# A change to a kernel

A Trainium2 kernel in Tile for eight cores. Each change is traced through the code before it is run; then its result is given, and at the end why.

## The reference

~~~python
import jax, jax.numpy as jnp
from jax import lax
import numpy as np
D_MODEL = 1024
BATCH = 1
SEQ = 1024
DEPTH = 1
CHUNK = 128
GM_GROUPS = 8
GM_WIDTH = 512
GM_GROUP_DIM = GM_WIDTH // GM_GROUPS
N_HEADS = 8
N_KV_HEADS = 2
HEAD_DIM = 64
Q_PER_KV = N_HEADS // N_KV_HEADS
Q_WIDTH = N_HEADS * HEAD_DIM
KV_WIDTH = N_KV_HEADS * HEAD_DIM
WINDOW = 128
BLOCK = 128
N_BRANCH = 2
D_FF = ((-(-8 * D_MODEL // 3) + 255) // 256) * 256
IN_WIDTH = 2 * GM_WIDTH + Q_WIDTH + 2 * KV_WIDTH + N_BRANCH * D_MODEL
N_MOD = 6
EPS = 1e-6
NEG_INF = -1e30
kernel_name = "hybrid_gmlp_swa_alibi_adaln_encoder"
def rmsnorm(x, gain):
    xf = x.astype(jnp.float32)
    y = xf * lax.rsqrt(jnp.mean(xf * xf, axis=-1, keepdims=True) + EPS)
    return (y * gain.astype(jnp.float32)).astype(x.dtype)
def alibi_slopes():
    h = jnp.arange(1, N_HEADS + 1, dtype=jnp.float32)
    return jnp.exp2(-8.0 * h / N_HEADS)
def gmlp_branch(u, v, v_gain, w_s, b_s):
    b, s, _ = u.shape
    u = jax.nn.gelu(u)
    v = rmsnorm(jax.nn.gelu(v), v_gain)
    v = v.reshape(b, s // CHUNK, CHUNK, GM_GROUPS, GM_GROUP_DIM)
    mixed = jnp.einsum('gts,bnsgc->bntgc', w_s, v) + b_s.T[None, None, :, :, None]
    return u * mixed.reshape(b, s, GM_WIDTH)
def window_attention_branch(q, k, v, q_gain, k_gain, sink):
    b, s, _ = q.shape
    nb = s // BLOCK
    q = rmsnorm(q.reshape(b, s, N_HEADS, HEAD_DIM), q_gain)
    k = rmsnorm(k.reshape(b, s, N_KV_HEADS, HEAD_DIM), k_gain)
    v = v.reshape(b, s, N_KV_HEADS, HEAD_DIM)
    qb = q.reshape(b, nb, BLOCK, N_KV_HEADS, Q_PER_KV, HEAD_DIM)
    def band(t):
        tp = jnp.pad(t, ((0, 0), (BLOCK, BLOCK), (0, 0), (0, 0)))
        tp = tp.reshape(b, nb + 2, BLOCK, N_KV_HEADS, HEAD_DIM)
        return jnp.concatenate([tp[:, :-2], tp[:, 1:-1], tp[:, 2:]], axis=2)
    kb, vb = band(k), band(v)
    logits = jnp.einsum('bnqkgd,bnskd->bnkgqs', qb, kb).astype(jnp.float32) * (HEAD_DIM ** -0.5)
    qi = jnp.arange(BLOCK)[:, None]
    kj = jnp.arange(3 * BLOCK)[None, :]
    dist = jnp.abs(kj - BLOCK - qi)
    kpos = jnp.arange(nb)[:, None] * BLOCK - BLOCK + jnp.arange(3 * BLOCK)[None, :]
    valid = (dist <= WINDOW)[None] & ((kpos >= 0) & (kpos < s))[:, None, :]
    slopes = alibi_slopes().reshape(N_KV_HEADS, Q_PER_KV)
    bias = -slopes[:, :, None, None] * dist.astype(jnp.float32)[None, None]
    logits = jnp.where(valid[None, :, None, None], logits + bias[None, None], NEG_INF)
    sink_logit = jnp.broadcast_to(
        sink.astype(jnp.float32).reshape(1, 1, N_KV_HEADS, Q_PER_KV, 1, 1),
        logits.shape[:-1] + (1,))
    probs = jax.nn.softmax(jnp.concatenate([logits, sink_logit], axis=-1), axis=-1)[..., :-1]
    out = jnp.einsum('bnkgqs,bnskd->bnqkgd', probs.astype(vb.dtype), vb)
    return out.reshape(b, s, Q_WIDTH)
def hybrid_layer(x, c, w_ada, b_ada, norm1_g, w_in, gm_v_g, gm_w_s, gm_b_s,
                 q_norm_g, k_norm_g, attn_sink, w_a, w_b, w_o, norm2_g,
                 w_ffn_in, w_ffn_out):
    mod = jax.nn.silu(c) @ w_ada + b_ada
    sh1, sc1, gt1, sh2, sc2, gt2 = jnp.split(mod[:, None, :], N_MOD, axis=-1)
    h = rmsnorm(x, norm1_g) * (1.0 + sc1) + sh1
    z = h @ w_in
    cuts = np.cumsum([GM_WIDTH, GM_WIDTH, Q_WIDTH, KV_WIDTH, KV_WIDTH, D_MODEL]).tolist()
    u, v, q, k, va, gate_a, gate_b = jnp.split(z, cuts, axis=-1)
    a_out = gmlp_branch(u, v, gm_v_g, gm_w_s, gm_b_s) @ w_a
    b_out = window_attention_branch(q, k, va, q_norm_g, k_norm_g, attn_sink) @ w_b
    merged = jax.nn.sigmoid(gate_a) * a_out + jax.nn.sigmoid(gate_b) * b_out
    x = x + gt1 * (merged @ w_o)
    h2 = rmsnorm(x, norm2_g) * (1.0 + sc2) + sh2
    f_gate, f_up = jnp.split(h2 @ w_ffn_in, 2, axis=-1)
    x = x + gt2 * ((jax.nn.silu(f_gate) * f_up) @ w_ffn_out)
    return x
def setup_float32(seed: int = 0) -> dict:
    key = jax.random.key(0)
    ks = jax.random.split(key, 20)
    f32 = jnp.float32
    def nrm(k, shape, scale):
        return jax.random.normal(k, shape, f32) * scale
    def gain(k, shape):
        return 1.0 + 0.02 * jax.random.normal(k, shape, f32)
    L, D = DEPTH, D_MODEL
    return {
        "x": nrm(ks[0], (BATCH, SEQ, D), 1.0),
        "c": nrm(ks[1], (BATCH, D), 1.0),
        "w_ada": nrm(ks[2], (L, D, N_MOD * D), 0.5 * D ** -0.5),
        "b_ada": nrm(ks[3], (L, N_MOD * D), 0.02),
        "norm1_g": gain(ks[4], (L, D)),
        "w_in": nrm(ks[5], (L, D, IN_WIDTH), D ** -0.5),
        "gm_v_g": gain(ks[6], (L, GM_WIDTH)),
        "gm_w_s": nrm(ks[7], (L, GM_GROUPS, CHUNK, CHUNK), CHUNK ** -0.5),
        "gm_b_s": gain(ks[8], (L, GM_GROUPS, CHUNK)),
        "q_norm_g": gain(ks[9], (L, HEAD_DIM)),
        "k_norm_g": gain(ks[10], (L, HEAD_DIM)),
        "attn_sink": nrm(ks[11], (L, N_HEADS), 0.5),
        "w_a": nrm(ks[12], (L, GM_WIDTH, D), GM_WIDTH ** -0.5),
        "w_b": nrm(ks[13], (L, Q_WIDTH, D), Q_WIDTH ** -0.5),
        "w_o": nrm(ks[14], (L, D, D), D ** -0.5),
        "norm2_g": gain(ks[15], (L, D)),
        "w_ffn_in": nrm(ks[16], (L, D, 2 * D_FF), D ** -0.5),
        "w_ffn_out": nrm(ks[17], (L, D_FF, D), D_FF ** -0.5),
    }
def reference_float32(x, c, w_ada, b_ada, norm1_g, w_in, gm_v_g, gm_w_s, gm_b_s,
              q_norm_g, k_norm_g, attn_sink, w_a, w_b, w_o, norm2_g,
              w_ffn_in, w_ffn_out):
    for l in range(DEPTH):
        x = hybrid_layer(x, c, w_ada[l], b_ada[l], norm1_g[l], w_in[l], gm_v_g[l],
                         gm_w_s[l], gm_b_s[l], q_norm_g[l], k_norm_g[l], attn_sink[l],
                         w_a[l], w_b[l], w_o[l], norm2_g[l], w_ffn_in[l], w_ffn_out[l])
    return x
_drawn_inputs = setup_float32
def setup_float32(seed=0):
    import zlib
    import numpy as np
    out = dict(_drawn_inputs(seed))
    spreads = {}
    factors = {'b_ada': 2.792,
     'norm1_g': 8.0,
     'gm_v_g': 8.0,
     'gm_b_s': 8.0,
     'q_norm_g': 8.0,
     'k_norm_g': 8.0,
     'attn_sink': 8.0,
     'norm2_g': 8.0}
    for name, (base, spread) in spreads.items():
        noise = np.random.default_rng([zlib.crc32(name.encode()), seed]).standard_normal(out[name].shape)
        drawn = base * np.exp(spread * noise) if base else spread * noise
        out[name] = __import__('jax').numpy.asarray(drawn.astype(out[name].dtype))
    for name, factor in factors.items():
        out[name] = (out[name] * factor).astype(out[name].dtype)
    return out
def setup_inputs():
    return {k: jnp.asarray(v).astype(jnp.bfloat16) for k, v in setup_float32(0).items()}
def reference(**inputs):
    out = reference_float32(**{k: v.astype(jnp.float32) for k, v in inputs.items()})
    return jax.tree.map(lambda v: v.astype(jnp.bfloat16), out)
~~~

## The kernel

This version passes the check below.

~~~python
import numpy as np
import ml_dtypes
import concourse.bass as bass
import concourse.tile as tile
from concourse import mybir
from concourse.masks import make_identity
from concourse.replica_groups import logical_to_physical_core_id as l2p
from concourse.libnrt import get_dma_mask_from_physical, CoreAddress
F32 = mybir.dt.float32
BF = mybir.dt.bfloat16
ALU = mybir.AluOpType
AF = mybir.ActivationFunctionType
ET = mybir.EngineType
MUL, ADD, MIN, POW = ALU.mult, ALU.add, ALU.min, ALU.pow
EPS = 1e-6
NFT = 11
PIECES = ((0, 0, 256), (0, 256, 256), (1, 0, 256), (1, 256, 256))
def input_shard_spec():
    return {
        "x": (None, ("core_a", "core_b"), None),
        "c": (None, ("core_a", "core_b", "hbm")),
        "w_ada": (None, ("core_a", "core_b", "hbm"), None),
        "gm_v_g": (None, "hbm"),
        "gm_w_s": (None, "hbm", None, None),
        "gm_b_s": (None, "hbm", None),
        "attn_sink": (None, "hbm"),
        "w_a": (None, None, "hbm"),
        "w_b": (None, None, "hbm"),
        "w_o": (None, "hbm", None),
        "w_ffn_out": (None, "hbm", None),
    }
def route(arm, dst_rank):
    base = arm.logical - arm.logical % 8
    to = l2p(base + dst_rank, arm.node_id_4)
    a = CoreAddress.from_physical(to)
    return dict(pid=a.pnc, routing_id=a.rid, dma_engine_mask=get_dma_mask_from_physical(arm.pa.phys, to))
def bias_table():
    tab = np.zeros((8, 128, 768), np.float32)
    for b in range(8):
        p0 = b - b % 2
        sc = 1.0 if b % 2 == 0 else 1.0 / 16
        q = np.arange(128)[:, None]
        s = np.arange(128)[None, :]
        for i in range(2):
            for kk in range(3):
                kb, qb = p0 - 1 + i + kk, p0 + i
                dist = np.abs(kb * 128 + s - qb * 128 - q)
                ok = (dist <= 128) & (0 <= kb < 8)
                tab[b, :, i * 384 + kk * 128:i * 384 + kk * 128 + 128] = np.where(ok, dist * sc, 1e30)
    return tab.reshape(1024, 768).astype(ml_dtypes.bfloat16)
def kernel(tc, ins, outs):
    nc = tc.nc
    V, S, G, PE, SP = nc.vector, nc.scalar, nc.gpsimd, nc.tensor, nc.sync
    out = outs[0]
    tab = nc.inline_tensor(bias_table(), name="bias_base")
    loads = []
    def after(d, other):
        tc.add_manual_dep(d.ins, other.ins.name, mybir.DependencyInfo(mybir.DependencyClass.Sync, mybir.DependencyReason.DATA), reason="queue depth")
    def load(dst, src, depth=3, dep=None):
        d = SP.dma_start(out=dst, in_=src)
        if dep is not None:
            after(d, dep)
        elif depth and len(loads) >= depth:
            after(d, loads[-depth])
        loads.append(d)
        return d
    def small(dst, src):
        SP.dma_start(out=dst, in_=src)
    with tc.sbuf_pool(name="sb", bufs=1) as sb, tc.sbuf_pool(name="wk", bufs=2) as wk, \
            tc.psum_pool(name="ps", bufs=8) as pp, \
            tc.manual_schedule(engines={ET.PE, ET.DVE, ET.Activation, ET.Pool, ET.SP}):
        def T(name, shape, dt=BF, on=None):
            return sb.tile(shape, dt, name=name, tag=on or name)
        def bank(shape, dt=F32):
            return pp.tile(shape, dt, name="bank", tag="bank")
        cs = T("cs", [128, 1]); ada1 = T("ada1", [128, 2048]); ada2 = T("ada2", [128, 4096])
        xs = T("xs", [128, 2, 1024])
        wqkv = T("wqkv", [128, 8, 384]); wv = T("wv", [128, 8, 256]); wu = T("wu", [128, 8, 256])
        wga = T("wga", [128, 8, 512]); wgb = T("wgb", [128, 8, 512])
        ws = T("ws", [128, 4, 128]); wsT = T("wsT", [128, 4, 128])
        base = T("base", [128, 768]); bias = T("bias", [128, 4, 768])
        wa = T("wa", [128, 4, 512]); wb = T("wb", [128, 4, 512]); wo = T("wo", [128, 4, 1024])
        wfi = [T(f"wfi{c}", [128, 2, 8, 512]) for c in range(2)]
        wfos = []
        pack = T("pack", [66, 128]); sink = T("sink", [128, 4]); vgain = T("vgain", [128, 256])
        bsb = T("bsb", [128, 2, 128])
        all1 = T("all1", [128, 8, 16], F32); all2 = T("all2", [128, 8, 32], F32)
        kv = T("kv", [128, 4, 192])
        svx = T("svx", [128, 2], F32); svr = T("svr", [128, 2], F32)
        ina = T("ina", [128, 2, 2, 128]); inb = T("inb", [128, 2, 2, 128])
        inar = T("inar", [128, 2, 2, 128]); inbr = T("inbr", [128, 2, 2, 128])
        prx = T("prx", [128, 2, 8, 128])
        erx = T("erx", [128, 2, 512])
        gat = [T(f"gat{q}", [128, 8, n]) for q, (blk, c0, n) in enumerate(PIECES)]
        xT = T("xT", [128, 2, 8, 128]); hT = T("hT", [128, 8, 256])
        w_ada = ins["w_ada"][0]
        small(xs[:, 0, :], ins["x"][0, 0:128, :])
        small(cs[:], ins["c"][0, :].unsqueeze(1))
        S.dma_start(out=ada1[:], in_=w_ada[:, 0:2048])
        small(xs[:, 1, :], ins["x"][0, 128:256, :])
        rows = [(pack[0:48, :], ins["b_ada"][0, :].rearrange("(k p) -> k p", p=128))]
        for i, nm in enumerate(("norm1_g", "norm2_g")):
            rows.append((pack[48 + 8 * i:56 + 8 * i, :], ins[nm][0, :].rearrange("(k p) -> k p", p=128)))
        for i, nm in enumerate(("q_norm_g", "k_norm_g")):
            rows.append((pack[64 + i:65 + i, :].rearrange("p (d n) -> p d n", d=2), ins[nm][0:1, :].unsqueeze(1).to_broadcast([1, 2, 64])))
        rows.append((sink[:], ins["attn_sink"][0, :].partition_broadcast(128)))
        pid = SP.partition_id()
        h = pid % 2
        warm = T("warm", [128, 512])
        V.memset(warm[:], 0.0)
        ones = T("ones", [128, 1])
        V.memset(ones[:], 1.0)
        onesf = T("onesf", [128, 128], F32)
        V.memset(onesf[:], 1.0)
        oneb = T("oneb", [128, 128])
        V.memset(oneb[:], 1.0)
        nhalf = T("nhalf", [128, 12], F32)
        V.memset(nhalf[:], -0.5)
        idf = T("idf", [128, 128], F32); idb = T("idb", [128, 128])
        make_identity(nc, idf[:])
        V.tensor_copy(idb[:], idf[:])
        tiny = T("tiny", [128, 1], F32)
        S.activation(tiny[:], nhalf[:, 0:1], AF.Gelu_apprx_tanh)
        wt = bank([128, 512])
        def heat(n):
            for _ in range(n):
                PE.matmul(wt[:], warm[:, 0:128], warm[:], start=True, stop=True)
        heat(8)
        with tc.collective(replica_groups=[list(range(8))], sems=20,
                           shared_outs=[t[:] for t in (all1, all2, svr, inar, inbr, prx, erx, *gat)] + [kv[:, 0, :], kv[:, 3, :]]) as cc:
            sem = list(cc.sems)
            hp = G.partition_id() % 2
            nsem = [0]
            def newsem():
                nsem[0] += 1
                return sem[nsem[0] - 1]
            def p2p(*pairs, wait=True):
                ss = [newsem() for _ in pairs]
                for arm in tc.SwitchCoreId([ET.Pool], n=128):
                    for (dst, src), s in zip(pairs, ss):
                        cc.remote_dma(dst, src, remote_sem=s, **route(arm, arm.logical % 8 ^ 1))
                def got():
                    for (dst, src), s in zip(pairs, ss):
                        cc.wait_inc(s, 16, acquire=[dst])
                return got() if wait else got
            def hops(arm, src_rank):
                return bin(get_dma_mask_from_physical(l2p(arm.logical - arm.logical % 8 + src_rank, arm.node_id_4), arm.pa.phys)).count("1")
            th = T("th", [128, 1], F32); thc = T("thc", [128, 1], F32); cb = T("cb", [128, 1])
            S.activation(th[:], cs[:], AF.Tanh, scale=0.5)
            for dst, src in rows:
                S.dma_start(out=dst, in_=src)
            V.tensor_scalar(thc[:], th[:], 0.5, 0.5, MUL, ADD)
            V.tensor_tensor(cb[:], thc[:], cs[:], MUL)
            xh = T("xh", [128, 2, 1024])
            ss = T("ssx", [128, 2, 2], F32); sm = T("smx", [128, 2], F32); rs = T("rsx", [128, 2], F32)
            def sumsq(i):
                S.activation(xh[:, i, 0:512], xs[:, i, 0:512], AF.Square, scale=1.0 / 32, accum_out=ss[:, i, 0:1])
                V.tensor_tensor_reduce(xh[:, i, 512:1024], xs[:, i, 512:1024], xs[:, i, 512:1024], 1.0 / 1024, EPS, MUL, ADD, accum_out=ss[:, i, 1:2])
            def rstd(i):
                V.tensor_tensor(sm[:, i:i + 1], ss[:, i, 0:1], ss[:, i, 1:2], ADD)
                G.tensor_tensor(rs[:, i:i + 1], sm[:, i:i + 1], nhalf[:, 0:1], POW)
            xr = [bank([128, 8, 128], BF) for _ in range(2)]
            xp = [bank([128, 8, 128], BF) for _ in range(2)]
            def xtrans(dst, src, i):
                for k in range(8):
                    PE.transpose(dst[i][:, k, :], src[:, i, k * 128:k * 128 + 128], idb[:])
            def gemv(w, n):
                m = bank([128, n])
                for j in range(n):
                    PE.matmul(m[:, j:j + 1], w[:, j * 128:j * 128 + 128], cb[:], start=True, stop=True)
                return m
            def spread(m, every, n, name):
                part = T("gm" + name, [128, n], F32)
                d = V.tensor_copy(part[:], m[:])
                sm_ = newsem()
                inc = cc.remote_dma_broadcast_einops(every[:], part[:], remote_sem=sm_, repeat="R p f -> S p R f")
                return d, lambda: cc.wait_inc(sm_, inc, acquire=[every[:]])
            def gather_mod(every, n, bias_, name):
                t = T("md" + name, [128, n], F32)
                V.tensor_reduce(t[:], every[:].rearrange("p r f -> p f r"), mybir.AxisListType.X, ADD)
                V.tensor_tensor(t[:], t[:], bias_, ADD)
                return t
            def xnorm(i):
                V.tensor_scalar(xh[:, i, :], xs[:, i, :], rs[:, i:i + 1], None, MUL)
            sumsq(0)
            rstd(0)
            xtrans(xr, xs, 0)
            xnorm(0)
            m1 = gemv(ada1, 16)
            sent1, got1 = spread(m1, all1, 16, "1")
            sumsq(1)
            rstd(1)
            xtrans(xp, xh, 0)
            xtrans(xr, xs, 1)
            pk = bank([128, 66], BF)
            PE.transpose(pk[:], pack[:], idb[0:66, 0:66])
            vec = T("vec", [128, 66], F32)
            V.tensor_copy(vec[:], pk[:])
            for c in (8, 32):
                V.tensor_scalar(vec[:, c:c + 8], vec[:, c:c + 8], 1.0, None, ADD)
            got1()
            w_in = ins["w_in"][0].rearrange("(k p) n -> p k n", p=128)
            load(wqkv[:, 0:4, 0:256], w_in[:, 0:4, bass.ds(1024 + h * 256, 256)], depth=0)
            def load_kv(k0, dep=None):
                for j in (0, 1):
                    load(wqkv[:, k0:k0 + 4, 256 + j * 64:320 + j * 64], w_in[:, k0:k0 + 4, bass.ds(1536 + j * 128 + h * 64, 64)], depth=0, dep=dep)
            load_kv(0)
            load(wqkv[:, 4:8, 0:256], w_in[:, 4:8, bass.ds(1024 + h * 256, 256)], dep=sent1)
            load_kv(4)
            load(base[:], tab[bass.ds(pid * 128, 128), :], depth=0)
            load(wv[:, 0:4, :], w_in[:, 0:4, bass.ds(512 + h * 256, 256)], depth=0)
            load(wv[:, 4:8, :], w_in[:, 4:8, bass.ds(512 + h * 256, 256)])
            load(wu[:, 0:4, :], w_in[:, 0:4, bass.ds(h * 256, 256)])
            load(wu[:, 4:8, :], w_in[:, 4:8, bass.ds(h * 256, 256)])
            smalls = []
            smalls.append((vgain[:], ins["gm_v_g"][0, :].partition_broadcast(128)))
            for par in (0, 1):
                smalls.append((bsb[par * 64:par * 64 + 64, :, :], ins["gm_b_s"][0].rearrange("(gp par) t -> par gp t", par=2)[par].partition_broadcast(64)))
            for w, col in ((wga, 1792), (wgb, 2816)):
                for k0 in (0, 2, 4, 6):
                    load(w[:, k0:k0 + 2, :], w_in[:, k0:k0 + 2, bass.ds(col + h * 512, 512)])
                    if smalls:
                        small(*smalls.pop(0))
                if w is wga:
                    load(ws[:], ins["gm_w_s"][0].rearrange("g t s -> t g s"))
            for k in range(0, 4096, 1024):
                load(ada2[:, k:k + 1024], w_ada[:, 2048 + k:3072 + k])
            for w, nm in ((wa, "w_a"), (wb, "w_b")):
                r = ins[nm][0]
                load(w[:, 0:2, :], r[bass.ds(h * 256, 256), :].rearrange("(k p) n -> p k n", p=128))
                load(w[:, 2:4, :], r[bass.ds(256 - h * 256, 256), :].rearrange("(k p) n -> p k n", p=128))
            for k in range(4):
                load(wo[:, k, :], ins["w_o"][0, k * 128:k * 128 + 128, :])
            w_fi = ins["w_ffn_in"][0].rearrange("(k p) n -> p k n", p=128)
            fi = lambda gu, c: w_fi[:, :, bass.ds(h * 1408 + gu * 2816 + c * 512, 512 if c < 2 else 384)]
            def load_fi(c):
                for k0 in (0, 2, 4, 6):
                    for gu in (0, 1):
                        load(wfi[c][:, gu, k0:k0 + 2, :], fi(gu, c)[:, k0:k0 + 2, :])
            def load_fi2():
                for gu, on in enumerate(("ada2", "wqkv")):
                    w = T(f"wfi2{gu}", [128, 8, 384], on=on)
                    wfi2.append(w)
                    for k0, k1 in ((0, 3), (3, 6), (6, 8)):
                        load(w[:, k0:k1, :], fi(gu, 2)[:, k0:k1, :])
            wfi2 = []
            def load_fo():
                places = ((0, 2, "xs"), (2, 2, "xh"), (4, 2, "ada1"), (6, 2, "wv"), (8, 2, "wu"), (10, 1, "hT"))
                ws_ = [T(f"wfo{f0}", [128, nf, 1024], on=on) for f0, nf, on in places]
                for c0, off in ((512, 512 - h * 512), (0, h * 512)):
                    for w, (f0, nf, on) in zip(ws_, places):
                        src = ins["w_ffn_out"][0, f0 * 128:(f0 + nf) * 128, :].rearrange("(f p) n -> p f n", p=128)
                        load(w[:, :, c0:c0 + 512], src[:, :, bass.ds(off, 512)])
                for w, (f0, nf, on) in zip(ws_, places):
                    wfos.extend(w[:, f, :] for f in range(nf))
            load_fi(0)
            load_fi(1)
            md1 = gather_mod(all1, 16, vec[:, 0:16], "1")
            sh1 = md1[:, 0:8]
            a1 = T("a1", [128, 8], F32)
            xnorm(1)
            V.tensor_tensor(a1[:], md1[:, 8:16], vec[:, 48:56], MUL)
            heat(2)
            xtrans(xp, xh, 1)
            for k in range(8):
                for i in range(2):
                    if i == 0:
                        V.tensor_scalar(hT[:, k, 0:128], xp[0][:, k, :], a1[:, k:k + 1], sh1[:, k:k + 1], MUL, ADD)
                    else:
                        S.activation(hT[:, k, 128:256], xp[1][:, k, :], AF.Identity, bias=sh1[:, k:k + 1], scale=a1[:, k:k + 1])
            A = [bank([128, 384]) for _ in range(2)]
            VP = bank([128, 2, 256])
            def z_mm(out_, k, i, w):
                PE.matmul(out_, hT[:, k, i * 128:i * 128 + 128], w, start=k == 0, stop=k == 7)
            for k, i in [(0, 0), (1, 0)] + [(k + 2 * (1 - i), i) for k in range(6) for i in (1, 0)] + [(6, 1), (7, 1)]:
                z_mm(A[i][:], k, i, wqkv[:, k, :])
            uT = T("uT", [128, 2, 256])
            up = bank([128, 2, 256])
            qk = T("qk", [128, 2, 6, 64])
            ssk = T("ssk", [128, 2], F32); rk = T("rk", [128, 2], F32)
            ssq = T("ssq", [128, 2, 4], F32); rq = T("rq", [128, 2, 4], F32)
            gv = T("gv", [128, 2, 256]); vh = T("vh", [128, 2, 256])
            sqk = wk.tile([128, 2, 64], F32, name="sqk", bufs=1)
            sqq = [wk.tile([128, 4, 64], F32, name="sqq") for _ in range(2)]
            for i in range(2):
                S.activation(sqk[:, i, :], A[i][:, 256:320], AF.Square, scale=0.125, accum_out=ssk[:, i:i + 1])
            for i in range(2):
                S.activation(sqq[i][:], A[i][:, 0:256], AF.Square, scale=0.125)
            for i in range(2):
                S.activation(kv[:, 1 + i, 128:192], A[i][:, 320:384], AF.Copy)
            for j in range(4):
                V.tensor_scalar(bias[:, j, :], base[:], 2.0 ** -(j + 1), None, MUL)
            l2 = [T(f"l2{j}", [128, 385], F32) for j in range(4)]
            gqk = T("gqk", [128, 1], F32)
            V.scalar_tensor_tensor(gqk[:], vec[:, 64:65], -0.125, vec[:, 65:66], MUL, MUL)
            nsink = T("nsink", [128, 4], F32)
            V.tensor_scalar(nsink[:], sink[:], -1.0, None, MUL)
            for j in range(4):
                V.tensor_copy(l2[j][:, 384:385], nsink[:, j:j + 1])
            V.tensor_scalar(ssk[:], ssk[:], EPS, None, ADD)
            G.tensor_tensor(rk[:], ssk[:], nhalf[:, 0:2], POW)
            V.tensor_reduce(ssq[:, 0, :], sqq[0][:], mybir.AxisListType.X, ADD)
            for i in range(2):
                V.tensor_scalar(qk[:, i, 4:6, :], A[i][:, 256:320].unsqueeze(1).to_broadcast([128, 2, 64]), rk[:, i:i + 1], None, MUL)
            V.tensor_scalar(ssq[:, 0, :], ssq[:, 0, :], EPS, None, ADD)
            V.tensor_reduce(ssq[:, 1, :], sqq[1][:], mybir.AxisListType.X, ADD)
            V.tensor_scalar(ssq[:, 1, :], ssq[:, 1, :], EPS, None, ADD)
            for i in range(2):
                G.tensor_tensor(rq[:, i, :], ssq[:, i, :], nhalf[:, 0:4], POW)
            for j in range(2):
                S.activation(xT[:, j, :, :], xr[j][:], AF.Copy)
            tk = bank([128, 2, 128], BF)
            for i in range(2):
                for k in range(8):
                    if (i, k) == (1, 7):
                        for i2 in range(2):
                            PE.transpose(tk[:, i2, :], qk[:, i2, 4:6, :].rearrange("p a b -> p (a b)"), idb[:])
                    z_mm(VP[:, i, :], k, i, wv[:, k, :])
            V.tensor_copy(kv[:, 1:3, 0:128], tk[:])
            sh = newsem()
            for arm in tc.SwitchCoreId([ET.Pool], n=128):
                r = arm.logical % 8
                cc.remote_dma(kv[:, 3, :], kv[:, 1, :], remote_sem=sh, **route(arm, (r + 6) % 8))
                cc.remote_dma(kv[:, 0, :], kv[:, 2, :], remote_sem=sh, **route(arm, (r + 2) % 8))
                cc.wait_inc(sh, hops(arm, (r + 6) % 8) + hops(arm, (r + 2) % 8), acquire=[kv[:, 0, :], kv[:, 3, :]])
            S.activation(gv[:], VP[:], AF.Gelu_apprx_tanh)
            def vss(i):
                V.tensor_tensor_reduce(vh[:, i, :], gv[:, i, :], gv[:, i, :], 1.0, 0.0, MUL, ADD, accum_out=svx[:, i:i + 1])
            qT = T("qT", [128, 2, 2, 128])
            tq = bank([128, 2, 2, 128], BF)
            def qmul(i):
                V.tensor_tensor(qk[:, i, 0:4, :], A[i][:, 0:256].rearrange("p (a b) -> p a b", b=64), rq[:, i, :].unsqueeze(2).to_broadcast([128, 4, 64]), MUL)
            def qtrans(i):
                for hh in range(2):
                    PE.transpose(tq[:, i, hh, :], qk[:, i, 2 * hh:2 * hh + 2, :].rearrange("p a b -> p (a b)"), idb[:])
            def qevac(i):
                V.tensor_scalar(qT[:, i, :, :], tq[:, i, :, :], gqk[:, 0:1], None, MUL)
            qmul(0)
            for t in range(2):
                for k in range(8):
                    if (t, k) == (1, 4):
                        qtrans(0)
                    PE.matmul(up[:, t, :], wu[:, k, t * 128:t * 128 + 128], hT[:, k, :], start=k == 0, stop=k == 7)
            vss(0)
            qevac(0)
            vss(1)
            got_sv = p2p((svr[:], svx[:]), wait=False)
            qmul(1)
            S.activation(uT[:], up[:], AF.Gelu_apprx_tanh)
            S.activation(tiny[:], nhalf[:, 0:1], AF.Exp)
            got_sv()
            tg = [T("tga", [128, 2, 4, 128]), T("tgb", [128, 2, 4, 128])]
            def gate_mm(s, blk, gp=None, ts=range(4)):
                w = (wga, wgb)[s]
                gp = gp or bank([128, 4, 128])
                for t in ts:
                    for k in range(8):
                        PE.matmul(gp[:, t, :], w[:, k, t * 128:t * 128 + 128], hT[:, k, blk * 128:blk * 128 + 128], start=k == 0, stop=k == 7)
                return gp
            def gate(s, blk, gp=None, t0=0):
                S.activation(tg[s][:, blk, t0:4, :], (gp or gate_mm(s, blk))[:, t0:4, :], AF.Tanh, scale=0.5)
            svt = T("svt", [128, 2], F32); rv = T("rv", [128, 2], F32)
            pr = T("pr", [128, 2, 4, 385])
            mn = T("mn", [128, 2, 4], F32); den = T("den", [128, 2, 4], F32); rd = T("rd", [128, 2, 4], F32)
            pT = T("pT", [128, 2, 3, 4, 128])
            Ls = {}
            def logit(i, j):
                L = bank([128, 384])
                p0 = (j % 2) * 64
                PE.matmul(L[:], qT[p0:p0 + 64, i, j // 2, :], kv[p0:p0 + 64, i:i + 3, 0:128], start=True, stop=True)
                Ls[i, j] = L
            def smax(i, j):
                V.tensor_tensor_reduce(l2[j][:, 0:384], Ls[i, j][:], bias[:, j, i * 384:i * 384 + 384], 1.0, nsink[:, j:j + 1], ADD, MIN, accum_out=mn[:, i, j:j + 1])
                S.activation(pr[:, i, j, :], l2[j][:], AF.Exp, bias=mn[:, i, j:j + 1], scale=-1.0, accum_out=den[:, i, j:j + 1])
            def sdiv(i, j):
                V.reciprocal(rd[:, i, j:j + 1], den[:, i, j:j + 1])
                V.tensor_scalar(pr[:, i, j, 0:384], pr[:, i, j, 0:384], rd[:, i, j:j + 1], None, MUL)
            def ptrans(i):
                tps = []
                for hh in range(2):
                    tp = bank([128, 2, 3, 128], BF)
                    for jj in range(2):
                        for kb in range(3):
                            PE.transpose(tp[:, jj, kb, :], pr[:, i, 2 * hh + jj, kb * 128:kb * 128 + 128], idb[:])
                    tps.append(tp)
                return tps
            def pevac(i, hh, tps, eng):
                dst = pT[:, i, :, 2 * hh:2 * hh + 2, :].rearrange("p k j q -> p j k q")
                if eng is V:
                    V.tensor_copy(dst, tps[hh][:])
                else:
                    S.activation(dst, tps[hh][:], AF.Copy)
            def av_mm(i):
                O = bank([128, 2, 128])
                for par in range(2):
                    for kb in range(3):
                        PE.matmul(O[par * 64:par * 64 + 64, :, :], kv[:, i + kb, 128:192], pT[:, i, kb, par::2, :], start=kb == 0, stop=kb == 2)
                return O
            def av_send(i, O):
                V.tensor_copy(inb[:, i, :, :], O[:])
                return p2p((inbr[:, i, :, :], inb[:, i, :, :]), wait=False)
            ma = T("ma", [128, 2, 4, 128])
            mT = T("mT", [128, 2, 4, 128])
            def merge_mm(s, blk, t0, n):
                w, own, rcv = ((wa, ina, inar), (wb, inb, inbr))[s]
                ab = bank([128, n, 128])
                for t in range(n):
                    for k in range(4):
                        rhs = own[:, blk, k, :] if k < 2 else rcv[:, blk, k - 2, :]
                        PE.matmul(ab[:, t, :], w[:, k, (t0 + t) * 128:(t0 + t + 1) * 128], rhs, start=k == 0, stop=k == 3)
                return ab
            def merge_v(s, blk, t0, n, ab):
                dst = (ma, mT)[s][:, blk, t0:t0 + n, :]
                V.scalar_tensor_tensor(dst, tg[s][:, blk, t0:t0 + n, :], 1.0, ab[:], ADD, MUL)
                if s == 1:
                    V.tensor_tensor(dst, dst, ma[:, blk, t0:t0 + n, :], ADD)
            def merge(s, blk):
                n = 4 if s == 0 else 2
                for t0 in range(0, 4, n):
                    merge_v(s, blk, t0, n, merge_mm(s, blk, t0, n))
            for j in range(4):
                logit(0, j)
            qtrans(1)
            smax(0, 0)
            qevac(1)
            gate(0, 0)
            wsp = bank([128, 4, 128], BF)
            for g in range(4):
                PE.transpose(wsp[:, g, :], ws[:, g, :], idb[:])
            S.activation(wsT[:], wsp[:], AF.Copy)
            logit(1, 0)
            logit(1, 1)
            gp01 = gate_mm(0, 1)
            smax(0, 1)
            V.tensor_tensor(svt[:], svr[:], svx[:], ADD)
            V.tensor_scalar(svt[:], svt[:], 1.0 / 512, EPS, MUL, ADD)
            G.tensor_tensor(rv[:], svt[:], nhalf[:, 0:2], POW)
            smax(0, 2)
            for i in range(2):
                V.scalar_tensor_tensor(vh[:, i, :], gv[:, i, :], rv[:, i:i + 1], vgain[:], MUL, MUL)
            M = bank([128, 2, 2, 128])
            for i in range(2):
                for g in range(4):
                    PE.matmul(M[(g % 2) * 64:(g % 2) * 64 + 64, i, g // 2, :], vh[:, i, g * 64:g * 64 + 64], wsT[:, g, :], start=True, stop=True)
            gate(0, 1, gp01)
            sdiv(0, 0)
            smax(0, 3)
            ts = [wk.tile([128, 2, 128], F32, name="gm") for _ in range(2)]
            for i in range(2):
                V.tensor_tensor(ts[i][:], M[:, i, :, :], bsb[:], ADD)
            sdiv(0, 1)
            for i in range(2):
                V.tensor_tensor(ina[:, i, :, :], ts[i][:], uT[:, :, i * 128:i * 128 + 128], MUL)
            got_ina = p2p((inar[:], ina[:]), wait=False)
            sdiv(0, 2)
            sdiv(0, 3)
            gate(1, 0)
            smax(1, 0)
            logit(1, 2)
            logit(1, 3)
            m2 = gemv(ada2, 32)
            tps = ptrans(0)
            pevac(0, 0, tps, V)
            pevac(0, 1, tps, S)
            smax(1, 1)
            _, got2 = spread(m2, all2, 32, "2")
            got_ina()
            smax(1, 2)
            sdiv(1, 0)
            gp11 = gate_mm(1, 1, ts=(0, 1))
            S.activation(tg[1][:, 1, 0:2, :], gp11[:, 0:2, :], AF.Tanh, scale=0.5)
            O = av_mm(0)
            smax(1, 3)
            got_b0 = av_send(0, O)
            got2()
            sdiv(1, 1)
            sdiv(1, 2)
            sdiv(1, 3)
            merge(0, 0)
            merge(0, 1)
            tps = ptrans(1)
            pevac(1, 0, tps, V)
            pevac(1, 1, tps, S)
            md2 = gather_mod(all2, 32, vec[:, 16:48], "2")
            gt1h = T("gt1h", [128, 8], F32); a2 = T("a2", [128, 8], F32); gsel = T("gsel", [128, 4], F32)
            sh2 = md2[:, 8:16]
            V.tensor_scalar(gt1h[:], md2[:, 0:8], 0.5, None, MUL)
            V.tensor_tensor(a2[:], md2[:, 16:24], vec[:, 56:64], MUL)
            got_b0()
            merge_v(1, 0, 0, 2, merge_mm(1, 0, 0, 2))
            O = av_mm(1)
            got_b1 = av_send(1, O)
            merge_v(1, 0, 2, 2, merge_mm(1, 0, 2, 2))
            got_b1()
            load_fi2()
            load_fo()
            ptx = T("ptx", [128, 2, 8, 128])
            x1 = T("x1", [128, 2, 8, 128], on="wga")
            xa = T("xa", [128, 2, 8, 129], on="pr")
            hx = T("hx", [128, 2, 8, 129], on="pT")
            x1b = T("x1b", [128, 2, 4, 128])
            for blk in range(2):
                V.tensor_copy(hx[:, blk, :, 128], sh2)
                V.tensor_copy(xa[:, blk, :, 128], sh2)
            def wout(blk):
                po = [bank([128, 4, 128]) for _ in range(2)]
                for k0 in (0, 2):
                    for half in range(2):
                        for d in range(4):
                            for k in (k0, k0 + 1):
                                PE.matmul(po[half][:, d, :], wo[:, k, (half * 4 + d) * 128:(half * 4 + d + 1) * 128], mT[:, blk, k, :], start=k == 0 and d == 0, stop=k == 3 and d == 3)
                return po
            def wpost(blk, po):
                V.tensor_tensor(ptx[:, blk, 0:4, :], po[0][:], gt1h[:, 0:4].unsqueeze(2).to_broadcast([128, 4, 128]), MUL)
                for d in range(4, 8):
                    S.activation(ptx[:, blk, d, :], po[1][:, d - 4, :], AF.Copy, scale=gt1h[:, d:d + 1])
                p2p(*[(prx[:, blk, hf * 4:hf * 4 + 4, :], ptx[:, blk, hf * 4:hf * 4 + 4, :]) for hf in range(2)])
            rst = [T(f"rst{b}", [128, 128], F32) for b in range(2)]
            sq1s = []
            def xadd(blk):
                for hf in range(2):
                    sl = slice(hf * 4, hf * 4 + 4)
                    V.tensor_tensor(x1[:, blk, sl, :], ptx[:, blk, sl, :], xT[:, blk, sl, :], ADD)
            def fold(blk):
                sq1 = wk.tile([128, 8, 128], BF, name="sq1")
                sq1s.append(sq1)
                lo, hi = slice(0, 4), slice(4, 8)
                def add(sl):
                    V.tensor_tensor(x1[:, blk, sl, :], x1[:, blk, sl, :], prx[:, blk, sl, :], ADD)
                def xa_s(ds_):
                    for d in ds_:
                        S.activation(xa[:, blk, d, 0:128], x1[:, blk, d, :], AF.Copy, scale=a2[:, d:d + 1])
                def xa_v():
                    V.tensor_tensor(xa[:, blk, lo, 0:128], x1[:, blk, lo, :], a2[:, lo].unsqueeze(2).to_broadcast([128, 4, 128]), MUL)
                def square(sl):
                    S.activation(sq1[:, sl, :], x1[:, blk, sl, :], AF.Square)
                add(hi)
                if blk:
                    yield
                    square(hi)
                add(lo)
                if blk:
                    yield
                    square(lo)
                else:
                    xa_s(range(4, 8))
                xa_v()
                if blk:
                    yield
                    xa_s((4, 5))
                    yield
                    xa_s((6, 7))
                else:
                    square(slice(0, 8))
                G.tensor_copy(x1b[:, blk, :, :], x1[:, blk, bass.ds(hp * 4, 4), :])
                yield
            def stats(blk):
                st = bank([128, 1])
                for d in range(8):
                    PE.matmul(st[:], sq1s[blk][:, d, :], ones[:], start=d == 0, stop=d == 7)
                ms = wk.tile([128, 1], F32, name="ms2"); r2 = wk.tile([128, 1], F32, name="r2")
                V.tensor_scalar(ms[:], st[:], 1.0 / 1024, EPS, MUL, ADD)
                G.tensor_tensor(r2[:], ms[:], nhalf[:, 0:1], POW)
                return r2
            def diag(r2):
                dg = wk.tile([128, 128], F32, name="dg")
                V.tensor_scalar(dg[:], idf[:], r2[:, 0:1], None, MUL)
                return dg
            def norm_mm(dg):
                rp = bank([128, 128])
                PE.matmul(rp[:], onesf[:], dg[:], start=True, stop=True)
                return rp
            def norm(blk, rp):
                S.activation(rst[blk][:], rp[:], AF.Copy)
                for hf in range(2):
                    sl = slice(hf * 4, hf * 4 + 4)
                    V.tensor_tensor(hx[:, blk, sl, 0:128], xa[:, blk, sl, 0:128], rst[blk][:].unsqueeze(1).to_broadcast([128, 4, 128]), MUL)
            act = T("act", [128, 2, NFT, 128], on="bias")
            def ffn_in(blk, p, raw=False):
                gu = bank([128, 2, 129])
                for s in range(2):
                    w = wfi[p // 4][:, s, :, :] if p < 8 else wfi2[s]
                    for k in range(8):
                        PE.matmul(gu[:, s, :], w[:, k, (p % 4) * 128:(p % 4) * 128 + 128], (xa if raw else hx)[:, blk, k, :], start=k == 0, stop=k == 7)
                return gu
            todo = []
            def finish(keep=0):
                while len(todo) > keep:
                    blk, p, u, bu, sg = todo.pop(0)
                    V.scalar_tensor_tensor(act[:, blk, p, :], u, bu, sg[:], ADD, MUL)
            def ffn_act(blk, p, gu, raw=False):
                bg = wk.tile([128, 1], F32, name="bg", bufs=4)
                sg = wk.tile([128, 128], F32, name="sg", bufs=4)
                V.tensor_copy(bg[:], gu[:, 0, 128:129])
                g, u = gu[:, 0, 0:128], gu[:, 1, 0:128]
                if raw:
                    gr = wk.tile([128, 2, 128], F32, name="gr", bufs=3)
                    V.tensor_tensor(gr[:], gu[:, :, 0:128], rst[blk][:].unsqueeze(1).to_broadcast([128, 2, 128]), MUL)
                    g, u = gr[:, 0, :], gr[:, 1, :]
                S.activation(sg[:], g, AF.Silu, bias=bg[:, 0:1])
                todo.append((blk, p, u, gu[:, 1, 128:129], sg))
                finish(1)
            def residual(blk):
                tx = bank([128, 4, 128], BF)
                for d in range(4):
                    PE.transpose(tx[:, d, :], x1b[:, blk, d, :], idb[:])
                S.activation(x1t[:, blk, :], tx[:].rearrange("p a b -> p (a b)"), AF.Copy)
            def mm(blk, c0, n):
                op = bank([128, n])
                for f in range(NFT):
                    PE.matmul(op[:], act[:, blk, f, :], wfos[f][:, c0:c0 + n], start=f == 0, stop=f == NFT - 1)
                return op
            def ffn_out_other(blk):
                for c0 in (0, 256):
                    op = mm(blk, 512 + c0, 256)
                    S.activation(etx[:, blk, c0:c0 + 256], op[:], AF.Copy)
                    p2p((erx[:, blk, c0:c0 + 256], etx[:, blk, c0:c0 + 256]))
            def ffn_out_own(blk):
                bs = wk.tile([128, 512], F32, name="bs", bufs=1)
                for c0 in (0, 256):
                    sl = slice(c0, c0 + 256)
                    V.tensor_tensor(bs[:, sl], erx[:, blk, sl], gt2[:, sl], MUL)
                    V.tensor_tensor(bs[:, sl], bs[:, sl], x1t[:, blk, sl], ADD)
                for q, (b, c0, n) in enumerate(PIECES):
                    if b != blk:
                        continue
                    op = mm(blk, c0, n)
                    tm = wk.tile([128, 256], F32, name="tm")
                    V.tensor_tensor(tm[:, 0:n], op[:], gt2[:, c0:c0 + n], MUL)
                    V.tensor_tensor(gat[q][:, 0, :], tm[:, 0:n], bs[:, c0:c0 + n], ADD)
                mine = [(q, newsem()) for q, (b, c0, n) in enumerate(PIECES) if b == blk]
                for arm in tc.SwitchCoreId([ET.Pool], n=128):
                    r = arm.logical % 8
                    for q, s in mine:
                        if r:
                            cc.remote_dma(gat[q][:, r, :], gat[q][:, 0, :], remote_sem=s, **route(arm, 0))
                        else:
                            cc.wait_inc(s, sum(hops(arm, o) for o in range(1, 8)), acquire=[gat[q][:, 1:8, :]])
                for q, s in mine:
                    b, c0, n = PIECES[q]
                    dst = out[0].rearrange("(a b p) (hh c) -> b p a hh c", b=2, p=128, hh=2)[blk][:, :, :, c0:c0 + n]
                    src = gat[q][:].rearrange("p (a hh) c -> p a hh c", hh=2)
                    for hh in range(2):
                        SP.dma_start(out=dst[:, :, hh, :], in_=src[:, :, hh, :], cond=pid < 1)
            wpost(0, wout(0))
            merge_v(1, 1, 0, 2, merge_mm(1, 1, 0, 2))
            xadd(0)
            gate(1, 1, gate_mm(1, 1, gp11, (2, 3)), 2)
            S.activation(tiny[:], nhalf[:, 0:1], AF.Silu)
            merge_v(1, 1, 2, 2, merge_mm(1, 1, 2, 2))
            list(fold(0))
            po1 = wout(1)
            x1t = T("x1t", [128, 2, 512], on="tga")
            etx = T("etx", [128, 2, 512], on="tgb")
            gt2 = T("gt2", [128, 512], F32, on="mT")
            gus = [ffn_in(0, p, True) for p in range(2)]
            r20 = stats(0)
            gus += [ffn_in(0, p, True) for p in range(2, 4)]
            wpost(1, po1)
            dg0 = diag(r20)
            rp0 = norm_mm(dg0)
            xadd(1)
            gus += [ffn_in(0, p, True) for p in range(4, 5)]
            norm(0, rp0)
            for p in range(4):
                ffn_act(0, p, gus[p], True)
            ffn_act(0, 4, gus[4], True)
            pieces = fold(1)
            for p in range(5, 10):
                ffn_act(0, p, ffn_in(0, p))
                next(pieces, None)
            G.tensor_copy(gsel[:], md2[:, bass.ds(hp * 4 + 24, 4)])
            gu = ffn_in(0, 10)
            r21 = stats(1)
            ffn_act(0, 10, gu)
            gus = [ffn_in(1, p, True) for p in range(2)]
            rp1 = norm_mm(diag(r21))
            gus.append(ffn_in(1, 2, True))
            norm(1, rp1)
            gd = T("gd", [128, 4, 128], on="base")
            for p in range(NFT):
                ffn_act(1, p, gus[p] if p < 3 else ffn_in(1, p), p < 3)
                if p in (3, 4, 5, 6):
                    V.tensor_scalar(gd[:, p - 3, :], idb[:], gsel[:, p - 3:p - 2], None, MUL)
                if p == 7:
                    gb = bank([128, 4, 128])
                    PE.matmul(gb[:], oneb[:], gd[:], start=True, stop=True)
                    S.activation(gt2[:], gb[:].rearrange("p a b -> p (a b)"), AF.Copy)
                if p in (3, 4):
                    residual(p - 3)
                if p == 7:
                    finish()
                    ffn_out_other(0)
                    ffn_out_own(0)
            finish()
            ffn_out_other(1)
            ffn_out_own(1)
~~~

## The check

Each version is built for the chip and then run in the instruction-level simulator with its race detector on. The run must end, and the outputs must be finite and agree with the reference within bounds. A version can fail by a data race, a semaphore race, a deadlock, NaN or inf, wrong values, a read of memory that it has not written, or a refusal by the build. The simulator fills memory that was never written with NaN and refuses most reads of bytes that still belong to an earlier tile. Tile gives a tile its slot at its first write; tiles of one tag take their slots in the order in which the code first writes them, while other ready work may be reordered; a deadlock over slots is found when the kernel is built. The race detector takes semaphore waits and drains, with what follows from them, as order. Queue order serves between TensorE's matmuls and transposes, except in the row-tile case below; on another engine it does not order a compute instruction's write after an earlier compute instruction's read, whatever the distance. It also counts as data races, when nothing orders them, two engines on one PSUM bank and 32-partition quadrant, reads included; two matmuls from different row tiles of one tiling mode into one bank and quadrant; and two Pool instructions in which different Q7 cores both read or both write the same 16 partitions, the cores being counted from each operand's start partition. A wait on an engine's compute instruction covers its earlier compute instructions. Most reads of SBUF or PSUM bytes last written under another tensor's name are refused, padding included.

## Change 1, to the kernel above

~~~diff
--- before.py
+++ after.py
@@ -82,7 +82,7 @@
         wa = T("wa", [128, 4, 512]); wb = T("wb", [128, 4, 512]); wo = T("wo", [128, 4, 1024])
         wfi = [T(f"wfi{c}", [128, 2, 8, 512]) for c in range(2)]
         wfos = []
-        pack = T("pack", [66, 128]); sink = T("sink", [128, 4]); vgain = T("vgain", [128, 256])
+        pack = T("pack", [64, 128]); packq = T("packq", [2, 128]); sink = T("sink", [128, 4]); vgain = T("vgain", [128, 256])
         bsb = T("bsb", [128, 2, 128])
         all1 = T("all1", [128, 8, 16], F32); all2 = T("all2", [128, 8, 32], F32)
         kv = T("kv", [128, 4, 192])
@@ -94,18 +94,27 @@
         gat = [T(f"gat{q}", [128, 8, n]) for q, (blk, c0, n) in enumerate(PIECES)]
         xT = T("xT", [128, 2, 8, 128]); hT = T("hT", [128, 8, 256])
         w_ada = ins["w_ada"][0]
+        small(cs[:], ins["c"][0, :].unsqueeze(1))
         small(xs[:, 0, :], ins["x"][0, 0:128, :])
-        small(cs[:], ins["c"][0, :].unsqueeze(1))
         S.dma_start(out=ada1[:], in_=w_ada[:, 0:2048])
         small(xs[:, 1, :], ins["x"][0, 128:256, :])
         rows = [(pack[0:48, :], ins["b_ada"][0, :].rearrange("(k p) -> k p", p=128))]
         for i, nm in enumerate(("norm1_g", "norm2_g")):
             rows.append((pack[48 + 8 * i:56 + 8 * i, :], ins[nm][0, :].rearrange("(k p) -> k p", p=128)))
+        late = []
         for i, nm in enumerate(("q_norm_g", "k_norm_g")):
-            rows.append((pack[64 + i:65 + i, :].rearrange("p (d n) -> p d n", d=2), ins[nm][0:1, :].unsqueeze(1).to_broadcast([1, 2, 64])))
-        rows.append((sink[:], ins["attn_sink"][0, :].partition_broadcast(128)))
+            late.append((packq[i:i + 1, :].rearrange("p (d n) -> p d n", d=2), ins[nm][0:1, :].unsqueeze(1).to_broadcast([1, 2, 64])))
+        late.append((sink[:], ins["attn_sink"][0, :].partition_broadcast(128)))
         pid = SP.partition_id()
         h = pid % 2
+        w_in = ins["w_in"][0].rearrange("(k p) n -> p k n", p=128)
+        load(wqkv[:, 0:4, 0:256], w_in[:, 0:4, bass.ds(1024 + h * 256, 256)], depth=0)
+        def load_kv(k0, dep=None):
+            for j in (0, 1):
+                load(wqkv[:, k0:k0 + 4, 256 + j * 64:320 + j * 64], w_in[:, k0:k0 + 4, bass.ds(1536 + j * 128 + h * 64, 64)], depth=0, dep=dep)
+        load_kv(0)
+        for dst, src in rows:
+            small(dst, src)
         warm = T("warm", [128, 512])
         V.memset(warm[:], 0.0)
         ones = T("ones", [128, 1])
@@ -147,8 +156,6 @@
                 return bin(get_dma_mask_from_physical(l2p(arm.logical - arm.logical % 8 + src_rank, arm.node_id_4), arm.pa.phys)).count("1")
             th = T("th", [128, 1], F32); thc = T("thc", [128, 1], F32); cb = T("cb", [128, 1])
             S.activation(th[:], cs[:], AF.Tanh, scale=0.5)
-            for dst, src in rows:
-                S.dma_start(out=dst, in_=src)
             V.tensor_scalar(thc[:], th[:], 0.5, 0.5, MUL, ADD)
             V.tensor_tensor(cb[:], thc[:], cs[:], MUL)
             xh = T("xh", [128, 2, 1024])
@@ -189,22 +196,18 @@
             m1 = gemv(ada1, 16)
             sent1, got1 = spread(m1, all1, 16, "1")
             sumsq(1)
+            for dst, src in late:
+                S.dma_start(out=dst, in_=src)
             rstd(1)
             xtrans(xp, xh, 0)
             xtrans(xr, xs, 1)
-            pk = bank([128, 66], BF)
-            PE.transpose(pk[:], pack[:], idb[0:66, 0:66])
-            vec = T("vec", [128, 66], F32)
+            pk = bank([128, 64], BF)
+            PE.transpose(pk[:], pack[:], idb[0:64, 0:64])
+            vec = T("vec", [128, 64], F32)
             V.tensor_copy(vec[:], pk[:])
             for c in (8, 32):
                 V.tensor_scalar(vec[:, c:c + 8], vec[:, c:c + 8], 1.0, None, ADD)
             got1()
-            w_in = ins["w_in"][0].rearrange("(k p) n -> p k n", p=128)
-            load(wqkv[:, 0:4, 0:256], w_in[:, 0:4, bass.ds(1024 + h * 256, 256)], depth=0)
-            def load_kv(k0, dep=None):
-                for j in (0, 1):
-                    load(wqkv[:, k0:k0 + 4, 256 + j * 64:320 + j * 64], w_in[:, k0:k0 + 4, bass.ds(1536 + j * 128 + h * 64, 64)], depth=0, dep=dep)
-            load_kv(0)
             load(wqkv[:, 4:8, 0:256], w_in[:, 4:8, bass.ds(1024 + h * 256, 256)], dep=sent1)
             load_kv(4)
             load(base[:], tab[bass.ds(pid * 128, 128), :], depth=0)
@@ -292,7 +295,11 @@
                 V.tensor_scalar(bias[:, j, :], base[:], 2.0 ** -(j + 1), None, MUL)
             l2 = [T(f"l2{j}", [128, 385], F32) for j in range(4)]
             gqk = T("gqk", [128, 1], F32)
-            V.scalar_tensor_tensor(gqk[:], vec[:, 64:65], -0.125, vec[:, 65:66], MUL, MUL)
+            pkq = bank([128, 2], BF)
+            PE.transpose(pkq[:], packq[:], idb[0:2, 0:2])
+            vecq = T("vecq", [128, 2], F32)
+            V.tensor_copy(vecq[:], pkq[:])
+            V.scalar_tensor_tensor(gqk[:], vecq[:, 0:1], -0.125, vecq[:, 1:2], MUL, MUL)
             nsink = T("nsink", [128, 4], F32)
             V.tensor_scalar(nsink[:], sink[:], -1.0, None, MUL)
             for j in range(4):
~~~

### Trace

1. Hunks in order.
 - (a) `pack` goes from 66 to 64 rows, and a tile `packq` [2,128] bf16 is added.
 - (b) The `cs` and `xs[0]` loads swap on SP. The q/k norm gains and `sink` move to the list `late`. `w_in`, the first three `wqkv` loads and `load_kv` move ahead of the memsets. `rows` now go out on SP.
 - (c) The old ACT loop over `rows` goes.
 - (d) `late` goes out on ACT after `sumsq(1)`. `pk` becomes [128,64] with identity `idb[0:64, 0:64]`, and `vec` becomes [128,64]. The old `wqkv` block goes.
 - (e) A new bank `pkq` [128,2] bf16, a transpose, `vecq` [128,2] fp32 and its copy; `gqk` reads `vecq`.

2. Does `pack` still have every row written before `PE.transpose(pk[:], pack[:], idb[0:64, 0:64])`? `b_ada` has 6144 values, so 48 rows, 0 to 47. `norm1_g` takes 48:56 and `norm2_g` takes 56:64. That is 64 rows of 128 columns. The DMAs are traced before the transpose, so Tile makes it wait for them, whichever queue issues them.

3. Does anything still index `vec` past 63? The reads are `vec[:, 0:16]`, `vec[:, 16:48]`, `vec[:, 48:56]`, `vec[:, 56:64]`, and the adds at `c` = 8 and 32 reach 39. The old 64:65 and 65:66 reads appear only in the replaced `gqk` line. No index is left out of bounds.

4. `packq`: i = 0 writes `packq[0:1, :]` viewed as p d n with d=2, n=64, from a source [1,2,64]; i = 1 writes row 1 likewise. All 2x128 elements are written by ACT DMAs issued after `sumsq(1)`. The transpose of `packq` is far later in the text, so the dependency is write then read. Row 0 is q, row 1 is k, so column 0 of `pkq` is q and column 1 is k. `gqk` = q * -0.125 * k, as before.

5. Is the new transpose legal? Input is bf16 on 2 partitions from partition 0, identity `idb[0:2, 0:2]` is bf16 at partition 0, output [128,2] bf16 in PSUM, the input dtype. The PSUM page warns that a 2-byte transpose writes two slots at a time as one word, and an odd count damages the neighbour. Here the run is 2 elements, starting at the tile's start, an aligned pair, so each lands in place. For `pk` the run is 64, even. Both use row tile position 0 and go to banks of their own, so no second row tile meets them.

6. The reader `V.tensor_copy(vecq[:], pkq[:])` reads bf16 in PSUM and writes fp32 to SBUF; VectorE may read any dtype there. The scalar_tensor_tensor then has two SBUF inputs from `vecq`, both starting at partition 0, so no quadrant mismatch. Back to back on VectorE, copy then use: a same-engine read after write needs a semaphore, and Tile traces the pair and supplies it. The values are fresh.

7. Can the new bank exhaust the eight slots or close a cycle? First writes in order: `wt`, `xr[0]`, `m1`, `xp[0]`, `xr[1]`, `pk`, `xp[1]`, `A[0]`, `A[1]`, then `pkq`, `VP`, `tk`, `up`, `tq`. At `pkq`, `m1` and `pk` have been copied out, `wt` ended with `heat(2)`, and `xp[0]`, `xp[1]` end with the `hT` evacuations that the `A` matmuls already need. Live are `xr[0]`, `xr[1]`, `A[0]`, `A[1]`: four. `pkq` makes five, `VP` six, `tk` seven, `up` eight. `tq` is the ninth first write.

8. Which of those frees for `tq`? `pkq` is freed by the `vecq` copy. VectorE work before it is the four `bias` products, which need only `base`, and the `hT` evacuations. `xr` is freed by `S.activation(xT[:, j, :, :], xr[j][:], AF.Copy)`, whose ACT predecessors need only `A`. Neither waits for `tq` or `up`. So `tq` gets a slot, and by the four `logit(0, j)` banks `pkq` is long gone, leaving the later occupancy as it was. No cycle.

9. Can the two engines wait on each other at `pkq`? PE waits for the `packq` DMAs, issued by ACT right after `sumsq(1)`, which needs only `xs[1]` and earlier work. VectorE waits for PE at `vecq`; PE before `pkq` needs `hT`, already written by earlier VectorE and ACT instructions. The chain runs one way.

10. SP order: the three early `wqkv` loads use `depth=0` and no dependency, so `load` adds no wait to them. They are still the first three entries of `loads`, so every `loads[-depth]` later names the same load. `load(wqkv[:, 4:8, 0:256], ..., dep=sent1)` still follows `sent1`'s definition, and `load_kv(4)` follows it. The `h` register is made by `pid = SP.partition_id()` just above the moved loads, on the issuing engine.

11. The moved `wqkv` loads hit a tag whose first tenant is `wqkv` itself; `wfi20` is on `ada2` and `wfi21` on `wqkv`, both written far later. The written ranges are unchanged: 0:256, 256:320 and 320:384 of columns for k 0:4. `sink` is written by a late DMA, and its first reader `nsink` is traced after it.

12. Space is near the limit, so in bytes per partition, padded to 32.
 - Tiles made up to `hT`, before the change: 145280.
 - `warm` to `tiny`: 2688.
 - `th` to `a1` with `xh`, `gm1/2`, `md1/2`, `vec` at 288: 4992.
 - `uT` to `mT`, with `sqk`, `sqq`, four `l2` at 1568, `pr` 6176, `pT` 6144: 35328.
 - `gm` (2048), `ptx`, `x1b`, `rst`, `sq1`, `dg`, `sg`, `gr`, `bs`, `tm` and small ones: 23904.
 - Sum 212192.
 The change adds `packq` 256 and `vecq` 32 and takes 32 off `vec`: 212448. The usable space is about 212,800 (about 208 KiB), so a few hundred bytes remain. It fits, narrowly; a further reserve by the builder is not printed.

13. Semaphores: no `newsem()` is added, `sems=20` is untouched, and all remote traffic keeps its order. Removing the ACT loop over `rows` takes no explicit wait with it; Tile's waits follow the DMAs to SP.

14. Weighing: the change reorders loads and splits one transpose into two, with every row, column and dtype accounted for. The riskiest new access is the `pkq` transpose with its extra bank, closed by its even two-element run and by the `vecq` copy that frees the slot before `tq` needs it. The residual doubt is the few hundred bytes left of SBUF. The forecast is a pass.

Verdict before the run: it passes the check (chance of passing: 88 in 100).

### Result

The version passed the check.

## Why change 1 passed

A near version produced NaN or inf:

~~~text
concourse.bass_interp.WorkerFailure: Worker process crashed during simulation: 1 (exit code 1), 2 (exit code 1), 3 (exit code 1), 4 (exit code 1), 5 (exit code 1), 6 (exit code 1), 7 (exit code 1), 8 (exit code 1)
Worker 1 raised bass_rust.NonfiniteError: bank_254 has 8192 nan elements, 100%
(The other workers' errors are in this exception's `raised`, and on stderr.)
~~~

From that version to this one:

~~~diff
--- before.py
+++ after.py
@@ -108,4 +108,12 @@
         pid = SP.partition_id()
         h = pid % 2
+        w_in = ins["w_in"][0].rearrange("(k p) n -> p k n", p=128)
+        load(wqkv[:, 0:4, 0:256], w_in[:, 0:4, bass.ds(1024 + h * 256, 256)], depth=0)
+        def load_kv(k0, dep=None):
+            for j in (0, 1):
+                load(wqkv[:, k0:k0 + 4, 256 + j * 64:320 + j * 64], w_in[:, k0:k0 + 4, bass.ds(1536 + j * 128 + h * 64, 64)], depth=0, dep=dep)
+        load_kv(0)
+        for dst, src in rows:
+            small(dst, src)
         warm = T("warm", [128, 512])
         V.memset(warm[:], 0.0)
@@ -201,12 +209,4 @@
                 V.tensor_scalar(vec[:, c:c + 8], vec[:, c:c + 8], 1.0, None, ADD)
             got1()
-            w_in = ins["w_in"][0].rearrange("(k p) n -> p k n", p=128)
-            load(wqkv[:, 0:4, 0:256], w_in[:, 0:4, bass.ds(1024 + h * 256, 256)], depth=0)
-            def load_kv(k0, dep=None):
-                for j in (0, 1):
-                    load(wqkv[:, k0:k0 + 4, 256 + j * 64:320 + j * 64], w_in[:, k0:k0 + 4, bass.ds(1536 + j * 128 + h * 64, 64)], depth=0, dep=dep)
-            load_kv(0)
-            for dst, src in rows:
-                small(dst, src)
             load(wqkv[:, 4:8, 0:256], w_in[:, 4:8, bass.ds(1024 + h * 256, 256)], dep=sent1)
             load_kv(4)
~~~

The change could most easily have broken where `rows` fills `pack`. The old ACT loop went away, so its replacement `for dst, src in rows: small(dst, src)` must still come before `PE.transpose(pk[:], pack[:], idb[0:64, 0:64])`. It does: it stands just above the `warm` memset, so Tile sees write, then read, and makes the transpose wait for the SP DMAs.

The near version had that loop after `got1()`, below the transpose. Tile derives dependencies in code order, so the transpose read a `pack` that no instruction had yet written, and the DMAs became later writes. The check's text says the simulator fills unwritten memory with NaN. The message reports 8192 NaN elements, 100%, in a bank tile. 128 x 64 is 8192, the shape of `pk`, and no other printed bank tile has that count. The message prints no source operand, but only the transpose writes `pk`, and of its two inputs only `pack` was unwritten.

The two hunks move the loop together with the first `wqkv` loads. Those loads were sound in either place, since their readers come later; only the loop decides. In the original kernel the ACT loop over `rows` also preceded the transpose. The `late` DMAs likewise precede the `packq` transpose.

On a chip. No chip run of this version is shown, and a pass in the simulator leaves that open.

The trace in hindsight. The forecast was right. Step 2 decided it: it counted 64 rows and noted that the DMAs are "traced before the transpose", which is exactly what the near version lacked. Step 4 did the same for `packq`. One wording in step 7 is wrong: in its own list `tq` is the fourteenth first write, not the ninth; nine is the count of banks live at that point if none is freed, and the argument of step 8 stands. The sums of step 12 recount to 212192, then 212448, leaving a few hundred bytes. Step 14 named the `pkq` transpose as the riskiest access, while the near run shows that the moved writes to `pack` were the tighter spot. Step 12 left open "a further reserve by the builder", which no printed line shows; the pass settles that the tiles fit, and that no slot cycle arises from the bank added at `pkq`.

To carry over. When loads are moved between queues or places in a Tile kernel, check that each one still stands in the code above the first instruction that reads its tile; code order decides which access is the write that the read waits for.
